# A change to a kernel

A Trainium2 kernel in raw Bass. Each change is traced through the code before it is run; then its result is given, and at the end why.

## The inputs

From the reference program:

~~~python
D_MODEL = 2048
BATCH = 1
SEQ = 256
DEPTH = 2
N_MIXERS = 2
N_LAYERS_A = (DEPTH + 1) // 2
N_LAYERS_B = DEPTH // 2
DSA_PATTERNS = ((128, 1), (512, 4), (2048, 16))
DSA_GROUPS = len(DSA_PATTERNS)
DSA_HEADS = 16
DSA_HEAD_DIM = 128
DSA_WIDTH = DSA_HEADS * DSA_HEAD_DIM
DSA_BLOCK = 128
DSA_IN = 3 * DSA_GROUPS * DSA_WIDTH + DSA_WIDTH
MLA_HEADS = 16
MLA_Q_RANK = 512
MLA_KV_RANK = 512
MLA_NOPE = 128
MLA_ROPE = 64
MLA_V = 128
MLA_WIDTH = MLA_HEADS * MLA_V
MLA_IN = MLA_Q_RANK + MLA_KV_RANK + MLA_ROPE + MLA_WIDTH
MLA_QBLOCK = 128
ROPE_THETA = 10000.0
RMS_EPS = 1e-6
LN_EPS = 1e-5
DEEPNORM_ALPHA = (2 * DEPTH) ** 0.25
DEEPNORM_BETA = (8 * DEPTH) ** -0.25
CHUNK = 64
EPS = 1e-6
NEG = -1e30
CONV_K = 4
HD_A = 128
W_A = D_MODEL // 2
H_A = W_A // HD_A
LOOKBACK = 8
BAND = (LOOKBACK + 1) * CHUNK
REL_MAX = 256
H_B = 4
W_B = D_MODEL // 2
HD_B = W_B // H_B
FORGET_BIAS = 3.0
W_C = D_MODEL // 2
N_BLK_C = 8
BLK_C = W_C // N_BLK_C
C_RG = 8.0
HD_D = 128
def setup_inputs(seed=0):
    out = dict(first_inputs(seed))
    for name, value in second_inputs(seed + 1).items():
        if name != "x":
            out[name + "_2"] = value
    return out
def setup_inputs(seed=0):
    import zlib
    import numpy as np
    out = dict(_drawn_inputs(seed))
    spreads = {}
    factors = {'mla_q_norm': 8.0,
     'mla_kv_norm': 8.0,
     'ev_qn_gain_2': 8.0,
     'ev_kn_gain_2': 8.0,
     'ev_rel_bias_2': 4.734,
     'od_conv_c_b_2': 4.293,
     'od_gate_b_2': 6.961,
     'od_onorm_2': 3.558}
    for name, (base, spread) in spreads.items():
        noise = np.random.default_rng([zlib.crc32(name.encode()), seed]).standard_normal(out[name].shape)
        drawn = base * np.exp(spread * noise) if base else spread * noise
        out[name] = jnp.asarray(drawn.astype(out[name].dtype))
    for name, factor in factors.items():
        out[name] = (out[name] * factor).astype(out[name].dtype)
    return out
~~~

## The kernel

This version passes the check below. Parts that the changes do not touch are left out, as marked.

~~~python
from contextlib import ExitStack
import math
import numpy as np
import concourse.bass as bass
import concourse.mybir as mybir
F32 = mybir.dt.float32
F32R = mybir.dt.float32r
I32 = mybir.dt.int32
ALU = mybir.AluOpType
ACT = mybir.ActivationFunctionType
AX = mybir.AxisListType
P = 128
D = 2048
S = 256
TB = S // P
KT = D // P
N = 512
# ... lines 18 to 20 left out
DEPTH = 2
ALPHA = (2 * DEPTH) ** 0.25
LN_EPS = 1e-5
EPS = 1e-6
THETA = 10000.0
# ... lines 26 to 31 stand in the diff
LAST_UNITS = ((0, 0), (0, 1), (0, 2), (1, 0), (1, 1), (1, 2), (0, 3), (1, 3))
EARLY = (6, 4, 6, 6)
# ... lines 34 to 42 left out
    def up(self, name):
        assert self.names[self.n % len(self.names)] == name, (name, self.names[self.n % len(self.names)])
        self.n += 1
        return self.sem, 1
    def at(self, turn, name):
        return self.sem, turn * len(self.names) + self.place[name] + 1
# ... lines 49 to 103 left out
def bc(ap, dim, n):
    u = ap.unsqueeze(dim)
    shape = list(u.shape)
    shape[dim] = n
    return u.broadcast_to(shape)
def row(v, n):
    return bass.AP(v.tensor, v.offset, [[0, P], [1, n]])
def flat(v):
    return v.rearrange("p a b -> p (a b)")
def build_program(nc, a, out, layers=(0, 1, 2, 3)):
    assert tuple(layers) == (0, 1, 2, 3)
    ctx = ExitStack()
    with ctx:
        def sb(name, shape, dt=F32):
            return ctx.enter_context(nc.sbuf_tensor(name, shape, dt))
        def marks(name, names):
            return Marks(ctx.enter_context(nc.semaphore(name)), names)
# ... lines 121 to 123 left out
        whi = sb("whi", [P, 4, 2, N], F32R)
        wlo = sb("wlo", [P, 4, 2, N], F32R)
        xx = sb("xx", [P, 2, KT, S], F32R)
        xh, xl = xx[:, 0], xx[:, 1]
        x = sb("x", [P, TB, D])
        y = sb("y", [P, TB, D])
        ident = sb("ident", [P, P])
        ones = sb("ones", [P, P])
        nhalf = sb("nhalf", [P, 64])
        small = sb("small", [P, 256])
        stats = sb("stats", [P, TB, 4, 6])
        mv = sb("mv", [P, TB, 2])
        rstd = sb("rstd", [P, TB])
        hrstd = sb("hrstd", [P, TB])
        vec = sb("vec", [P, 256])
# ... lines 139 to 142 left out
        ps = ctx.enter_context(nc.psum_tensor("ps", [P, 8, N], F32))
# ... lines 144 to 156 left out
        hi_done, lo_done, half_done = sem("hi_done"), sem("lo_done"), sem("half_done")
        x_in = [sem(f"x_in{q}") for q in range(4)]
        rows_in = [sem(f"rows_in{q}") for q in range(4)]
        first_in = [sem(f"first_in{h}") for h in range(4)]
        x_out = [sem(f"x_out{q}") for q in range(5)]
        vec_in, tab_in = sem("vec_in"), [sem("pos_in"), sem("inv_in")]
# ... lines 163 to 169 stand in the diff
        m0_g = marks("m0_g", "iota zero first0 first1 band0 band1 same1 same2")
        m0_d = marks("m0_d", "bits0 low0 high0 bits1 low1 high1")
# ... lines 172 to 180 stand in the diff
        hd_a = marks("hd_a", "exp pt")
# ... lines 182 to 257 left out
        class L2:
            HA, W, HB, DB = 8, 1024, 4, 256
            c = Carve()
            bias, braw = c(8, 3 * P), c(8, 3 * P)
# ... lines 262 to 307 left out
        class L3:
# ... lines 309 to 326 left out
            rlow = flat(lane[1].E)[:, S:2 * S]
            rg, rone = flat(lane[1].E)[:, 0:S], flat(lane[1].TRN)[:, 0:S]
            w, w_out = a["od_w_in_2"][0], a["od_w_out_2"][0]
        LNC = Carve(WORK - 2 * D)
# ... lines 331 to 336 stand in the diff
                ("lam", a["od_lambda_2"][0].rearrange("(c p) -> c p", p=P), 8),
                ("ev", a["ev_norm_2"][0].rearrange("(c p) -> c p", p=P), 16),
                ("od", a["od_norm_2"][0].rearrange("(c p) -> c p", p=P), 16),
# ... lines 340 to 353 stand in the diff
        def x_there(layer, g):
            if layer == 0:
                return x_in[g // 2], 16 * TB
            return ln_d.at(layer - 1, f"x{g}") if layer < 3 else add_d.at(2, f"add{(0, 1, 2, 4)[g // 2]}")
# ... lines 358 to 372 left out
        def by_heads(w, p, n):
            places = [(e * P, e * n, P) for e in range(2)] + [(S + e * (n - P), e * n + P, n - P) for e in range(2)]
# ... lines 375 to 409 left out
        def out_bank(s):
            return 2 * (s % 2)
# ... lines 412 to 455 left out
        nothing = iter(())
# ... lines 457 to 460 left out
        def sync(sp):
            first = [half_ for _, halves in list(weights())[0:2] for half_ in halves]
            for q in range(4):
# ... lines 464 to 466 left out
                dst, src = first[q]
# ... lines 468 to 498 left out
        def tensor(pe):
            half = [0]
            def unit(side, k0, n, bank, start, stop, fine=False, then=None):
                for s in range(2):
                    h = half[0]
                    pe.wait_ge(lo_done, h + 1)
                    for l in range(2):
                        k = k0 + 2 * s + l
                        hi, lo = whi[:, h % 4, l, 0:n], wlo[:, h % 4, l, 0:n]
                        for tb in range(TB):
# ... lines 509 to 512 left out
                            if l == 1 and tb == TB - 1:
                                m.then_inc(half_done, 1)
# ... lines 515 to 521 left out
                    if not fine:
                        next(side, None)
            def block_by_rows(side, bank, wait_x):
                for u in range(2):
# ... lines 526 to 532 stand in the diff
                            k = 8 * u + 4 * s + t
                            for c in range(2):
                                cols = slice(c * P, (c + 1) * P)
# ... lines 536 to 544 left out
                        m.then_inc(half_done, 1)
                        half[0] += 1
                        next(side, None)
            def few_columns(side, n, bank, layer=None, between=None):
                for s in range(2):
                    h = half[0]
                    pe.wait_ge(lo_done, h + 1)
                    both_, hi = few_both(h, n), few_high(h, n)
# ... lines 553 to 559 stand in the diff
                        if k == 0:
                            m = pe.matmul(ps[0:n, bank, 0:S], hi[:, t], xl[:, k, :], start=False, stop=False)
                        if t == 7:
                            m.then_inc(half_done, 1)
# ... lines 564 to 568 left out
            def project(side, n, bank, fine=False, then=None):
                for j in range(4):
                    unit(side, 4 * j, n, bank, j == 0, j == 3, fine, then and then(j))
# ... lines 572 to 575 left out
            def keep_warm(n, bank):
                for _ in range(n):
                    pe.matmul(ps[:, bank, 0:P], ident[:, :], ident[:, :], start=True, stop=True)
            def turn_x(layer, groups=range(8)):
                for g in groups:
# ... lines 581 to 606 stand in the diff
                        turn_x(layer, (g + 2,))
            def turning_x(layer):
                def then(j):
                    return (lambda: turn_x(layer, (2 * j, 2 * j + 1))) if j < 3 else None
                return then
# ... lines 612 to 617 left out
            def turning_y(layer, ready):
                def then(j):
                    def turn():
                        for i in (2 * j, 2 * j + 1):
                            if i < EARLY[layer]:
                                if i >= 2:
                                    pe.wait_ge(*yt_d.at(8 * layer + i - 2, "lo"))
# ... lines 625 to 633 stand in the diff
                            k = k0 + 2 * s + l
                            hi, lo = whi[:, h % 4, l], wlo[:, h % 4, l]
# ... lines 636 to 647 stand in the diff
                        turn_y(layer, i, *rest)
# ... lines 649 to 652 left out
                pe.wait_ge(*yt_d.at(8 * layer + EARLY[layer] - 1, "lo"))
                for u, (s, m) in enumerate(LAST_UNITS):
                    if u < 3 or u == 6:
                        pe.wait_ge(*yt_d.at(8 * layer + 2 * m + 1, "lo"))
                    if (u, s) in ((0, 0), (3, 1)):
                        pe.wait_ge(*free[s])
                    unit(side, 4 * QUARTERS[layer][m], N, out_bank(s), m == 0, m == 3, fine, {0: more, 4: late}.get(u))
                for s in range(2):
                    pe.wait_ge(*add_d.at(layer, f"add{s}"))
# ... lines 662 to 670 stand in the diff
                scores().then_inc(*hd_p.up("sc"))
                yield from turns(gap)
                pe.wait_ge(*hd_a.at(h, "exp"))
                turned().then_inc(*hd_p.up("tp"))
# ... lines 675 to 681 left out
            def tables():
# ... lines 683 to 685 left out
                pe.transpose(ps[:, 7, P:2 * P], vrows[:, 1, :], ident[:, :]).then_inc(*setup_p.up("vec"))
# ... lines 687 to 695 left out
            def heads0(pair):
                yield
                for hh in range(2):
# ... lines 699 to 705 left out
                    def turned():
                        for b in range(8):
                            m = pe.transpose(flat4[:, b * P:(b + 1) * P], L0.sm[:, b // 4, b % 4 * P:(b % 4 + 1) * P], ident[:, :])
                        return m
# ... lines 710 to 746 left out
            def unit_of_heads(side, kind):
                for s in range(2):
                    h = half[0]
                    pe.wait_ge(lo_done, h + 1)
                    for l in range(2):
                        k = 4 * kind + 2 * s + l
                        first, last = s + l == 0, s + l == 2
                        for g in range(2 if kind else 3):
                            o = ps[:, 2 * kind + g // 2, g % 2 * S:(g % 2 + 1) * S]
                            hi, lo = whi[:, h % 4, l, g * P:(g + 1) * P], wlo[:, h % 4, l, g * P:(g + 1) * P]
# ... lines 757 to 783 left out
                    def turned():
                        for b in range(3):
                            m = pe.transpose(ps[:, Q + 1, b * P:(b + 1) * P], L1.sm[:, b * P:(b + 1) * P], ident[:, :])
                        return m
# ... lines 788 to 856 left out
                    def turned():
                        for b in range(3):
                            m = pe.transpose(ps[:, Q + 1, b * P:(b + 1) * P], L2.sm[:, b * P:(b + 1) * P], ident[:, :])
                        return m
# ... lines 861 to 1054 left out
            def delta_gates():
# ... lines 1056 to 1058 left out
                pe.transpose(ps[:, Q + 1, 16:32], L3.rdec[0:16, P:S], ident[0:16, 0:16]).then_inc(*dg_p.up("cols"))
                yield from turns(16)
                pe.wait_ge(*dg_d.at(0, "gg"))
                pe.transpose(ps[0:8, Q + 2, 0:P], L3.gg[:, 0], ident[:, :])
                pe.transpose(ps[0:8, Q + 2, P:S], L3.gg[:, 1], ident[:, :]).then_inc(*dg_p.up("rg"))
                yield from turns(8)
                pe.wait_ge(*dg_d.at(0, "dec1"))
# ... lines 1066 to 1072 stand in the diff
                    qk3_a.at(2, "qk"), v3_a.at(1, "v"), qk3_a.at(3, "qk"), z3_d.at(0, "z"), z3_d.at(1, "z")]
            for n in range(12):
                pe.wait_ge(*free[n])
                project(side, N, 2 * (n % 2), fine=True,
                        then=turning_y(3, [[z3_d.at(2, "mul")], [], [], [], [], []]) if n == 11 else None)
            last_product(3, side, [yt_d.at(29, "lo"), z3_d.at(3, "z")], [], [z3_d.at(3, "mul")], fine=True)
        def scalar(act):
            half = [0]
            def split(h):
                if h >= 2 * len(widths):
                    return
                u = h // 2
                if h < 4:
                    act.wait_ge(first_in[h], 16)
                else:
                    act.wait_ge(raw_in[u % 4], loaded[u + 4])
                if h >= 4:
                    act.wait_ge(half_done, h - 3)
                n = widths[u]
                act.copy(whi[:, h % 4, :, 0:n] if n > FEW else few_high(h, n),
                         whole_half(raw[:, u % 4, 2 * (h % 2):2 * (h % 2) + 2], n)).then_inc(hi_done, 1)
# ... lines 1094 to 1103 left out
            def unit(side, fine=False, then=None):
                for s in range(2):
                    for step in range(3 if fine else 1):
                        if step == (1 if fine else 0):
                            split(half[0] + AHEAD)
                        next(side, None)
                    half[0] += 1
                    if fine:
                        next(side, None)
                    if s == 1 and then is not None:
                        then()
                    if not fine:
                        next(side, None)
            def few_columns(side, between=None):
                for s in range(2):
# ... lines 1119 to 1122 left out
                    if s == 0 and between is not None:
                        between()
            def project(side, fine=False, then=None):
                for j in range(4):
# ... lines 1127 to 1133 stand in the diff
                        for l in range(2):
                            k = 2 * g + l
                            m = act.activation(xh[:, k, :], ps[:, 4 + g % 4, l * S:(l + 1) * S], ACT.Copy,
                                               scale=vcol(GAINS[layer], 1, k))
                    m.then_inc(*xt_a.up("hi"))
            def turning_x(layer):
                def then(j):
                    return (lambda: turn_x(layer, (2 * j, 2 * j + 1))) if j < 3 else None
                return then
            def turn_y(layer, i):
                place, bank = y_place(layer, i)
                act.wait_ge(*yt_p.at(8 * layer + i, "t"))
                act.copy(in_order(layer, xh, place), turned_back(layer, bank)).then_inc(*yt_a.up("hi"))
# ... lines 1147 to 1154 left out
            def last_product(layer, side, fine=False):
# ... lines 1156 to 1161 left out
                        turn_y(layer, i)
# ... lines 1163 to 1187 stand in the diff
                for tb, w in enumerate(parts):
                    m = act.activation(w, w, ACT.Exp, bias=nb[:, tb:tb + 1], scale=scale, accum_out=den[:, tb:tb + 1])
# ... lines 1190 to 1198 left out
            def gate(turn, src, c, scratch, half_scale=None):
                if half_scale is None:
                    act.activation(y[:, :, c], src, ACT.Copy, scale=0.5).then_inc(*g1_a.up("half"))
                    if turn:
                        act.wait_ge(*g1_d.at(turn - 1, "gate"))
                    act.activation(scratch, src, ACT.Tanh, scale=0.5).then_inc(*g1_a.up("tanh"))
# ... lines 1205 to 1212 left out
            def scaled(dst, src):
                for tb in range(TB):
                    m = act.activation(dst(tb), src(tb), ACT.Copy, scale=rstd[:, tb:tb + 1])
                return m
# ... lines 1217 to 1223 stand in the diff
                        m.then_inc(*rms_a.up("sq"))
# ... lines 1225 to 1630 left out
        def vector(dve):
            half = [0]
            def split(h):
                if h >= 2 * len(widths):
                    return
                dve.wait_ge(hi_done, h + 1)
                n = widths[h // 2]
                hi = whi[:, h % 4, :, 0:n] if n > FEW else few_high(h, n)
                dve.tensor_tensor(wlo[:, h % 4, :, 0:n] if n > FEW else few_low(h, n),
                                  whole_half(raw[:, h // 2 % 4, 2 * (h % 2):2 * (h % 2) + 2], n),
                                  hi.bitcast(F32), ALU.subtract).then_inc(lo_done, 1)
# ... lines 1642 to 1650 left out
            def unit(side, fine=False, then=None):
                for s in range(2):
                    for step in range(3 if fine else 1):
                        if step == (2 if fine else 0):
                            split(half[0] + AHEAD)
                        next(side, None)
                    half[0] += 1
                    if fine:
                        next(side, None)
                    if s == 1 and then is not None:
                        then()
                    if not fine:
                        next(side, None)
# ... lines 1664 to 1671 left out
            def project(side, fine=False, then=None):
                for j in range(4):
# ... lines 1674 to 1680 stand in the diff
                    else:
                        for l in range(2):
                            k = 2 * g + l
                            m = dve.scalar_tensor_tensor(out=xl[:, k, :], in0=ps[:, 4 + g % 4, l * S:(l + 1) * S],
                                                         scalar=vcol(GAINS[layer], 1, k), in1=xh[:, k, :].bitcast(F32),
                                                         op0=ALU.mult, op1=ALU.subtract)
                    m.then_inc(*xt_d.up("lo"))
            def turning_x(layer):
                def then(j):
                    return (lambda: turn_x(layer, (2 * j, 2 * j + 1))) if j < 3 else None
                return then
            def turn_y(layer, i):
                place, bank = y_place(layer, i)
                dve.wait_ge(*yt_a.at(8 * layer + i, "hi"))
                dve.tensor_tensor(in_order(layer, xl, place), turned_back(layer, bank),
                                  in_order(layer, xh, place).bitcast(F32), ALU.subtract).then_inc(*yt_d.up("lo"))
# ... lines 1697 to 1704 left out
            def last_product(layer, side, alpha, fine=False):
# ... lines 1706 to 1712 left out
                def add(q):
                    b = out_bank(q)
                    c = slice(q * N, (q + 1) * N)
# ... lines 1716 to 1721 stand in the diff
                        dve.wait_ge(*add_d.at(layer, f"add{q}"))
                        for tb in range(TB):
# ... lines 1724 to 1805 stand in the diff
                if h:
# ... lines 1807 to 1811 left out
                dve.tensor_scalar(nb, mx, -scale, None, ALU.mult).then_inc(*hd_d.up("nb"))
# ... lines 1813 to 1825 left out
            def squares(layer):
                yield from turns(6)
                dve.wait_ge(*rms_a.at(layer - 2, "sq"))
                dve.tensor_scalar(rstd[:, :], small[:, 0:2], 1.0 / D, EPS, ALU.mult, ALU.add).then_inc(*rms_d.up("mean"))
                dve.wait_ge(*rms_g.at(layer - 2, "pow"))
                dve.tensor_scalar(hrstd[:, :], rstd[:, :], 0.5, None, ALU.mult).then_inc(*rms_d.up("half"))
# ... lines 1832 to 1844 left out
                dve.tensor_scalar(L0.kk, L0.ang, 1 / two_pi, magic, ALU.mult, ALU.add).then_inc(*rope_d.up("k0"))
# ... lines 1846 to 1864 left out
            def masks(i, dil):
                dve.wait_ge(*(m0_d.at(0, "high0") if i else m0_g.at(0, "zero")))
# ... lines 1867 to 1871 left out
            def tables():
# ... lines 1873 to 1881 left out
                cosines()
# ... lines 1883 to 1888 stand in the diff
                    dve.wait_ge(*s0_d.at(pair, f"sum{n}"))
# ... lines 1890 to 2062 left out
                dve.tensor_tensor(L2.gif, L2.gif, bc(L2.ifb, 1, TB), ALU.add).then_inc(*mg_d.up("bias"))
# ... lines 2064 to 2203 left out
            def delta(pair):
# ... lines 2205 to 2208 left out
                KINDS = (("q", v.QT), ("k", v.KT), ("v", v.VT))
# ... lines 2210 to 2351 left out
                dve.tensor_scalar(L3.hgb, vcol("gb", 16), 0.5, None, ALU.mult).then_inc(*c3_d.up("gb"))
# ... lines 2353 to 2388 left out
        def gpsimd(pool):
# ... lines 2390 to 2399 left out
            pool.memset(L0.mask, 0.0).then_inc(*m0_g.up("zero"))
            pool.wait_ge(*m0_g.at(0, "zero"))
# ... lines 2402 to 2416 left out
            for pair in range(8):
                for n in range(6):
# ... lines 2419 to 2423 left out
                    pool.tensor_tensor(L0.t1, L0.h[:, n], bc(L0.cosa, 1, 2), ALU.mult).then_inc(*p0_g.up(f"cos{n}"))
            def layer_norm(layer, last_head):
# ... lines 2426 to 2433 stand in the diff
            pool.memset(L1.kpt[0], 0.0)
            pool.memset(L1.kpt[1], 0.0).then_inc(*m1_g.up("pad"))
            pool.wait_ge(*m1_g.at(0, "zero"))
# ... lines 2437 to 2439 left out
            pool.tensor_tensor(small[:, 4:8], small[:, 4:8], nhalf[:, 0:4], ALU.pow).then_inc(*la_g.up("pow"))
            for quad in range(4):
                pool.wait_ge(*e1_a.at(quad, "out2"))
                pool.wait_ge(*(p1_d.at(quad - 1, "r") if quad else la_d.at(0, "k")))
                pool.tensor_tensor(L1.t1, L1.qr, bc(L1.cost, 1, 2), ALU.mult).then_inc(*p1_g.up("cos"))
            layer_norm(1, 31)
            pool.wait_ge(*ln_d.at(1, "x7"))
# ... lines 2447 to 2450 left out
            pool.memset(L2.maskt, 0.0).then_inc(*c2_g.up("zero"))
            pool.wait_ge(*c2_g.at(0, "zero"))
# ... lines 2453 to 2461 left out
            pool.tensor_tensor(rstd[:, :], rstd[:, :], nhalf[:, 0:TB], ALU.pow).then_inc(*rms_g.up("pow"))
            for pair in range(4):
                pool.wait_ge(*p2_d.at(pair, "mean"))
                pool.tensor_tensor(small[:, 56:64], small[:, 56:64], nhalf[:, 0:8], ALU.pow).then_inc(*p2_g.up("pow"))
# ... lines 2466 to 2484 left out
            pool.tensor_tensor(rstd[:, :], rstd[:, :], nhalf[:, 0:TB], ALU.pow).then_inc(*rms_g.up("pow"))
# ... lines 2486 to 2503 left out
                pool.tensor_tensor(sc[:, 0:8], sc[:, 0:8], nhalf[:, 0:8], ALU.pow).then_inc(*dg.up("pow"))
# ... lines 2505 to 2547 left out
~~~

## The check

Each version is built for the chip and then run in the instruction-level simulator with its race detector on. The run must end, and the outputs must be finite and agree with the reference within bounds. A version can fail by a data race, a semaphore race, a deadlock, NaN or inf, wrong values, a read of memory that it has not written, or a refusal by the build. The simulator fills memory that was never written with NaN and refuses most reads of bytes that still belong to an earlier tile.

## Change 1, to the kernel above

~~~diff
--- before.py
+++ after.py
@@ -26,6 +26,7 @@
 Q = 4
 AHEAD = 3
 FEW = 64
+PARTS = 3
 IN_ORDER = tuple(range(KT // 2))
 ORDERS = (IN_ORDER, (4, 5, 6, 7, 0, 1, 2, 3), IN_ORDER, IN_ORDER)
 QUARTERS = ((0, 1, 2, 3), (2, 3, 0, 1), (0, 1, 2, 3), (0, 1, 2, 3))
@@ -163,7 +164,7 @@
         ln_in, l2_in, l3_in = [sem("lng_in"), sem("lnb_in")], [sem("relb_in"), sem("ifb_in")], \
             [sem("gw_in"), sem("alog_in"), sem("dtb_in"), sem("onorm_in")]
         const = marks("const", "zero ident ones nhalf")
-        setup_d = marks("setup_d", "zero vec")
+        setup_d = marks("setup_d", "zero vec gain bias")
         setup_p = marks("setup_p", "vec")
         rope_d = marks("rope_d", "pos ang*2 k0 k1 r*3 lim rc gt sub end")
         rope_a, rope_p = marks("rope_a", "raw tab"), marks("rope_p", "tab")
@@ -172,9 +173,10 @@
         xt_p, xt_a, xt_d = marks("xt_p", "t"), marks("xt_a", "hi"), marks("xt_d", "lo")
         yt_p, yt_a, yt_d = marks("yt_p", "t"), marks("yt_a", "hi"), marks("yt_d", "lo")
         add_d, out_p = marks("add_d", "add*5"), marks("out_p", "half")
-        st_d = marks("st_d", "stats aggr var h")
-        ln_g, ln_a, ln_d = marks("ln_g", "pow"), marks("ln_a", "q*3"), \
-            marks("ln_d", "g0 x0 g1 x1 g2 x2 g3 x3 g4 x4 g5 x5 g6 x6 g7 x7")
+        st_d = marks("st_d", "stats0 aggr0 var0 h0 stats1 aggr1 var1 h1")
+        xt_t = marks("xt_t", "f")
+        ln_g, ln_a, ln_d = marks("ln_g", "pow0 pow1 gain bias"), marks("ln_a", "n00 n10 n20 n01 n11 n21 q*3"), \
+            marks("ln_d", "g3 x3 g4 x4 g5 x5 g6 x6 g7 x7")
         rms_a, rms_g, rms_d = marks("rms_a", "sq"), marks("rms_g", "pow"), marks("rms_d", "mean half")
         hd_p = marks("hd_p", "sc tp pv")
         hd_d = marks("hd_d", "mx nb rden fin")
@@ -331,6 +333,8 @@
         ln_gain, ln_bias = LNC(D), LNC(D)
         vrows = y[:, 0, 0:2 * P].rearrange("p (g c) -> p g c", g=2)
         rows = [("cd", a["od_conv_d_w_2"][0].rearrange("j (c p) -> (j c) p", p=P), 96),
+                *((f"{kind}{layer}", a[f"ln_{kind}"][layer - 1][0:PARTS * S].rearrange("(c p) -> c p", p=P), 2 * PARTS)
+                  for layer in (1, 2) for kind in "gb"),
                 ("cw", a["od_conv_c_w_2"][0].rearrange("j (c p) -> (j c) p", p=P), 32),
                 ("cb", a["od_conv_c_b_2"][0].rearrange("(c p) -> c p", p=P), 8),
                 ("gb", a["od_gate_b_2"][0].rearrange("(c p) -> c p", p=P), 16),
@@ -340,14 +344,29 @@
                 ("qn", a["ev_qn_gain_2"], 1), ("kn", a["ev_kn_gain_2"], 1),
                 ("mq", a["mla_q_norm"][0].rearrange("(c p) -> c p", p=P), 4),
                 ("mk", a["mla_kv_norm"][0].rearrange("(c p) -> c p", p=P), 4)]
+        FIRST_ROWS = 96 + 8 * PARTS
         places, at = {}, 0
         for name, _, n in rows:
-            places[name] = P * (at >= 96) + at - 96 * (at >= 96)
+            places[name] = P * (at >= FIRST_ROWS) + at - FIRST_ROWS * (at >= FIRST_ROWS)
             at += n
         VEC_IN = 16 * len(rows)
         def vcol(name, n, k=0):
             return vec[:, places[name] + k:places[name] + k + n]
         GAINS = {2: "ev", 3: "od"}
+        def part_gain(layer, k):
+            return vcol("g1", 1, k) if layer == 1 else small[:, 96 + k:97 + k]
+        def part_bias(layer, k):
+            return vcol("b1", 1, k) if layer == 1 else small[:, 104 + k:105 + k]
+        def xt_turn(layer, g, tb=None):
+            if layer in (1, 2):
+                return (8, 19)[layer - 1] + (g + PARTS if tb is None else PARTS * tb + g)
+            return g if layer == 0 else 30 + g
+        def exact(g, tb):
+            o = (PARTS * tb + g) * S
+            return y[:, 0, o:o + S].rearrange("p (l t) -> p l t", l=2)
+        def part_of_bank(g, tb, l):
+            o = tb * S + l * P
+            return ps[:, 4 + g, o:o + P]
         tokens = [slice(tb * P, (tb + 1) * P) for tb in range(TB)]
         def head_scales(h):
             return [small[:, 16 + 8 * (h % 4) + 2 * i:18 + 8 * (h % 4) + 2 * i] for i in range(4)]
@@ -526,7 +545,7 @@
                     for s in range(2):
                         h = half[0]
                         if wait_x:
-                            pe.wait_ge(*xt_d.at(2 * h + 1, "lo"))
+                            pe.wait_ge(*xt_d.at(xt_turn(0, 2 * h + 1), "lo"))
                         pe.wait_ge(lo_done, h + 1)
                         hi, lo = block_half(whi[:, h % 4]), block_half(wlo[:, h % 4])
                         for t in range(4):
@@ -553,7 +572,7 @@
                     for t in range(8):
                         k = 8 * s + t
                         if layer is not None and k % 2 == 0:
-                            pe.wait_ge(*xt_d.at(8 * layer + k // 2, "lo"))
+                            pe.wait_ge(*xt_d.at(xt_turn(layer, k // 2), "lo"))
                         if k:
                             pe.matmul(ps[0:n, bank, 0:S], hi[:, t], xl[:, k, :], start=False, stop=False)
                         m = pe.matmul(ps[0:low_at(n) + n, bank, 0:S], both_[:, t], xh[:, k, :], start=k == 0, stop=k == KT - 1)
@@ -581,26 +600,51 @@
                     if layer in (1, 2) or g % 2 == 0:
                         pe.wait_ge(*x_there(layer, g))
                     if g >= 4:
-                        pe.wait_ge(*xt_d.at(8 * layer + g - 4, "lo"))
+                        if layer in (1, 2) and g - 4 < PARTS:
+                            pe.wait_ge(*xt_d.at(xt_turn(layer, g - 4, 1), "lo"))
+                        else:
+                            pe.wait_ge(*xt_d.at(xt_turn(layer, g - 4), "lo"))
                     four(4 + g % 4, lambda l, tb: x[:, tb, (2 * g + l) * P:(2 * g + l + 1) * P]).then_inc(*xt_p.up("t"))
+            def turn_part(layer, g, tb):
+                pe.wait_ge(*ln_a.at(layer - 1, f"n{g}{tb}"))
+                for l in range(2):
+                    k = 2 * g + l
+                    m = pe.transpose(part_of_bank(g, tb, l), x[:, tb, k * P:(k + 1) * P], ident[:, :])
+                m.then_inc(*xt_p.up("t"))
             def first_slab(layer):
-                keep_warm(14, 7)
-                turn_x(layer, (0,))
-                keep_warm(6, 7)
-                for g in range(8):
+                def three(h, g, l, tb):
+                    k = 2 * g + l
+                    o, hi, lo = ps[:, tb, :], whi[:, h % 4, l], wlo[:, h % 4, l]
+                    pe.matmul(o, xh[:, k, tokens[tb]], hi, start=k == 0, stop=False)
+                    pe.matmul(o, xh[:, k, tokens[tb]], lo, start=False, stop=False)
+                    return pe.matmul(o, xl[:, k, tokens[tb]], hi, start=False, stop=k == KT - 1)
+                for g in range(PARTS):
+                    h = half[0] + g
+                    pe.wait_ge(*xt_d.at(xt_turn(layer, g, 0), "lo"))
+                    pe.wait_ge(lo_done, h + 1)
+                    three(h, g, 0, 0)
+                    if g == 2:
+                        turn_part(layer, 0, 1)
+                    three(h, g, 1, 0)
+                    if g == 0:
+                        turn_part(layer, 2, 0)
+                turn_part(layer, 1, 1)
+                for g in range(PARTS):
+                    pe.wait_ge(*xt_d.at(xt_turn(layer, g, 1), "lo"))
+                    three(half[0], g, 0, 1)
+                    three(half[0], g, 1, 1).then_inc(half_done, 1)
+                    half[0] += 1
+                    if g == 0:
+                        turn_part(layer, 2, 1)
+                    else:
+                        turn_x(layer, (g + 2,))
+                for g in range(PARTS, 8):
                     h = half[0]
-                    pe.wait_ge(*xt_d.at(8 * layer + g, "lo"))
+                    pe.wait_ge(*xt_d.at(xt_turn(layer, g), "lo"))
                     pe.wait_ge(lo_done, h + 1)
                     for l in range(2):
-                        k = 2 * g + l
-                        hi, lo = whi[:, h % 4, l], wlo[:, h % 4, l]
                         for tb in range(TB):
-                            o = ps[:, tb, :]
-                            pe.matmul(o, xh[:, k, tokens[tb]], hi, start=k == 0, stop=False)
-                            pe.matmul(o, xh[:, k, tokens[tb]], lo, start=False, stop=False)
-                            m = pe.matmul(o, xl[:, k, tokens[tb]], hi, start=False, stop=k == KT - 1)
-                        if k == 0:
-                            turn_x(layer, (1,))
+                            m = three(h, g, l, tb)
                     m.then_inc(half_done, 1)
                     half[0] += 1
                     if g < 6:
@@ -625,9 +669,9 @@
                                 turn_y(layer, i, *ready[i])
                     return turn
                 return then
-            def last_unit(k0, bank):
+            def last_units(k0, bank, layer):
                 for tb in range(TB):
-                    for s in range(2):
+                    for s in range(4):
                         h = half[0] + s
                         pe.wait_ge(lo_done, h + 1)
                         for l in range(2):
@@ -636,12 +680,14 @@
                             o = ps[:, bank + tb, :]
                             pe.matmul(o, xh[:, k, tokens[tb]], hi, start=False, stop=False)
                             pe.matmul(o, xh[:, k, tokens[tb]], lo, start=False, stop=False)
-                            m = pe.matmul(o, xl[:, k, tokens[tb]], hi, start=False, stop=s + l == 2)
+                            m = pe.matmul(o, xl[:, k, tokens[tb]], hi, start=False, stop=k == KT - 1)
+                            if tb and l == 0 and s >= 2:
+                                turn_part(layer + 1, s - 2, 0)
                         if tb:
                             m.then_inc(half_done, 1)
                     if tb == 0:
                         m.then_inc(*out_p.up("half"))
-                half[0] += 2
+                half[0] += 4
             def last_product(layer, side, free, rest, ended, fine=False):
                 def more():
                     for i in range(EARLY[layer], 6):
@@ -662,9 +708,9 @@
                     if layer == 2 or s == 0:
                         project(nothing, N, out_bank(s), fine=fine, then=turning_x(3) if s else None)
                         continue
-                    for j in range(3):
+                    for j in range(2):
                         unit(nothing, 4 * j, N, out_bank(s), j == 0, False, fine)
-                    last_unit(12, out_bank(s))
+                    last_units(8, out_bank(s), layer)
             def attend(h, scores, turned, pv, gap, last):
                 if h:
                     pe.wait_ge(*hd_a.at(h - 1, "pt"))
@@ -1066,7 +1112,7 @@
                 pe.transpose(ps[:, Q + 2, 0:8], L3.rdec[0:8, 0:P], ident[0:8, 0:8])
                 pe.transpose(ps[:, Q + 2, 8:16], L3.rdec[0:8, P:S], ident[0:8, 0:8]).then_inc(*dg_p.up("dcol"))
                 yield
-            pe.wait_ge(*xt_d.at(8 * 3 + 4, "lo"))
+            pe.wait_ge(*xt_d.at(xt_turn(3, 4), "lo"))
             few_columns(nothing, 16, Q, 3, between=lambda: turn_x(3, (6, 7)))
             side = lanes(delta_gates, delta, lru, lambda n: nothing)
             free = [add_d.at(2, "add2"), add_d.at(2, "add4"), x3_a.at(0, "x"), x3_a.at(1, "x"), qk3_a.at(0, "qk"), v3_a.at(0, "v"), qk3_a.at(1, "qk"),
@@ -1127,7 +1173,7 @@
                     unit(side, fine, then and then(j))
             def turn_x(layer, groups=range(8)):
                 for g in groups:
-                    act.wait_ge(*xt_p.at(8 * layer + g, "t"))
+                    act.wait_ge(*xt_p.at(xt_turn(layer, g), "t"))
                     if layer < 2:
                         m = act.copy(xh[:, 2 * g:2 * g + 2, :], ps[:, 4 + g % 4, :].rearrange("p (l t) -> p l t", l=2))
                     else:
@@ -1163,25 +1209,58 @@
                 for u in range(8):
                     unit(side, fine, {0: more, 4: late}.get(u))
                 for s in range(2):
-                    project(nothing, fine, turning_x(3) if layer == 2 and s else None)
+                    if layer >= 2 or s == 0:
+                        project(nothing, fine, turning_x(3) if layer == 2 and s else None)
+                        continue
+                    for j in range(2):
+                        unit(nothing, fine)
+                    split(half[0] + AHEAD)
+                    half[0] += 4
             def first_slab(layer):
-                def normalise(q, tb):
-                    v = x[:, tb, q * N:(q + 1) * N]
+                def normalised(tb, c):
+                    v = x[:, tb, c]
                     return act.activation(v, v, ACT.Identity, bias=hrstd[:, tb:tb + 1], scale=rstd[:, tb:tb + 1])
-                act.wait_ge(*st_d.at(layer - 1, "h"))
-                normalise(1, 0)
-                turn_x(layer, (0,))
-                normalise(1, 1).then_inc(*ln_a.up("q0"))
-                normalise(2, 0)
-                normalise(2, 1).then_inc(*ln_a.up("q1"))
-                normalise(3, 0)
-                turn_x(layer, (1,))
-                normalise(3, 1).then_inc(*ln_a.up("q2"))
+                def part(g, tb):
+                    normalised(tb, slice(g * S, (g + 1) * S)).then_inc(*ln_a.up(f"n{g}{tb}"))
+                def quarter(q):
+                    for tb in range(TB):
+                        m = normalised(tb, slice(max(q * N, PARTS * S), (q + 1) * N))
+                    m.then_inc(*ln_a.up(f"q{q - 1}"))
+                def turned(g, tb):
+                    act.wait_ge(*xt_p.at(xt_turn(layer, g, tb), "t"))
+                    for dst in (exact(g, tb), xh[:, 2 * g:2 * g + 2, tokens[tb]])[tb:]:
+                        for l in range(2):
+                            k = 2 * g + l
+                            m = act.activation(dst[:, l], part_of_bank(g, tb, l), ACT.Identity,
+                                               bias=part_bias(layer, k), scale=part_gain(layer, k))
+                    m.then_inc(*xt_a.up("hi"))
+                split(half[0])
+                act.wait_ge(*st_d.at(layer - 1, "h0"))
+                act.wait_ge(*setup_d.at(0, "bias"))
+                part(0, 0)
+                split(half[0] + 1)
+                part(1, 0)
+                turned(0, 0)
+                turned(1, 0)
+                part(2, 0)
+                split(half[0] + 2)
+                turned(2, 0)
+                act.wait_ge(*st_d.at(layer - 1, "h1"))
+                part(0, 1)
+                part(1, 1)
+                turned(0, 1)
+                part(2, 1)
+                turned(1, 1)
+                quarter(1)
                 for g in range(8):
                     split(half[0] + AHEAD)
                     half[0] += 1
-                    if g < 6:
+                    if g == 0:
+                        turned(2, 1)
+                    elif g < 6:
                         turn_x(layer, (g + 2,))
+                    if g < 2:
+                        quarter(g + 2)
             def attend(h, parts, scale, pt, tbank, gap, last):
                 mx, nb, den, rden = head_scales(h)
                 act.wait_ge(*hd_d.at(h, "nb"))
@@ -1217,7 +1296,9 @@
             def squares(layer):
                 for tb in range(TB):
                     if tb == 0:
-                        for g in range(1, 8, 2):
+                        if layer == 2:
+                            act.wait_ge(*ln_g.at(1, "bias"))
+                        for g in range(3 if layer == 2 else 1, 8, 2):
                             act.wait_ge(*x_there(layer, g))
                     m = act.activation(y[:, tb], x[:, tb], ACT.Square, accum_out=small[:, tb:tb + 1])
                     if tb == TB - 1:
@@ -1674,7 +1755,7 @@
                     unit(side, fine, then and then(j))
             def turn_x(layer, groups=range(8)):
                 for g in groups:
-                    dve.wait_ge(*xt_a.at(8 * layer + g, "hi"))
+                    dve.wait_ge(*xt_a.at(xt_turn(layer, g), "hi"))
                     if layer < 2:
                         m = dve.tensor_tensor(xl[:, 2 * g:2 * g + 2, :], ps[:, 4 + g % 4, :].rearrange("p (l t) -> p l t", l=2),
                                               xh[:, 2 * g:2 * g + 2, :].bitcast(F32), ALU.subtract)
@@ -1716,6 +1797,8 @@
                     dve.wait_ge(half_done, half[0])
                     if layer == 0:
                         dve.wait_ge(rows_in[q], 16)
+                    elif layer < 3 and q < 2:
+                        dve.wait_ge(*ln_g.at(layer - 1, "bias"))
                     dve.scalar_tensor_tensor(out=x[:, :, c], in0=x[:, :, c], scalar=alpha, in1=ps[:, b:b + 2, :],
                                              op0=ALU.mult, op1=ALU.add).then_inc(*add_d.up(f"add{q}"))
                     if alpha != 1.0:
@@ -1724,82 +1807,89 @@
                             m = dve.bn_stats(stats[:, tb, q], x[:, tb, c])
                 def last_add():
                     c = slice(3 * N, D)
-                    if layer == 0:
-                        dve.wait_ge(rows_in[3], 16)
                     for tb in range(TB):
-                        if tb == 0 and layer != 2:
-                            dve.wait_ge(*out_p.at(min(layer, 2), "half"))
-                        else:
-                            dve.wait_ge(half_done, half[0])
+                        dve.wait_ge(half_done, half[0])
                         dve.scalar_tensor_tensor(out=x[:, tb, c], in0=x[:, tb, c], scalar=alpha, in1=ps[:, out_bank(3) + tb, :],
                                                  op0=ALU.mult, op1=ALU.add).then_inc(*add_d.up(f"add{3 + tb}"))
-                        if alpha != 1.0:
-                            dve.wait_ge(*add_d.at(layer, f"add{3 + tb}"))
-                            m = dve.bn_stats(stats[:, tb, 3], x[:, tb, c])
-                    if alpha != 1.0:
-                        m.then_inc(*st_d.up("stats"))
                 for u in range(8):
                     unit(side, fine, {0: more, 4: late, 6: lambda: add(0), 7: lambda: add(1)}.get(u))
                 project(nothing, fine)
                 add(2)
-                if layer == 2:
-                    project(nothing, fine, turning_x(3))
+                if layer >= 2:
+                    project(nothing, fine, turning_x(3) if layer == 2 else None)
                     last_add()
                     return
-                for j in range(3):
+                for j in range(2):
                     unit(nothing, fine)
                 split(half[0] + AHEAD)
-                half[0] += 2
-                last_add()
+                half[0] += 4
             def first_slab(layer):
                 turn = layer - 1
                 def columns(g):
                     return slice(g * S, (g + 1) * S)
-                def centred(g):
-                    for tb in range(TB):
-                        v = x[:, tb, columns(g)]
-                        m = dve.scalar_tensor_tensor(out=v, in0=v, scalar=mv[:, tb, 0:1], in1=ln_gain[:, columns(g)],
-                                                     op0=ALU.subtract, op1=ALU.mult)
-                    m.then_inc(*ln_d.up(f"g{g}"))
-                def scaled(g):
-                    dve.wait_ge(*ln_d.at(turn, f"g{g}"))
-                    for tb in range(TB):
-                        v = x[:, tb, columns(g)]
-                        m = dve.scalar_tensor_tensor(out=v, in0=v, scalar=rstd[:, tb:tb + 1], in1=ln_bias[:, columns(g)],
-                                                     op0=ALU.mult, op1=ALU.add)
-                    m.then_inc(*ln_d.up(f"x{g}"))
+                def measured(tb):
+                    c = slice(3 * N, D)
+                    if tb == 0:
+                        dve.wait_ge(*out_p.at(turn, "half"))
+                    else:
+                        dve.wait_ge(half_done, half[0])
+                    if turn == 0:
+                        dve.wait_ge(rows_in[3], 16)
+                    dve.scalar_tensor_tensor(out=x[:, tb, c], in0=x[:, tb, c], scalar=ALPHA, in1=ps[:, out_bank(3) + tb, :],
+                                             op0=ALU.mult, op1=ALU.add).then_inc(*add_d.up(f"add{3 + tb}"))
+                    dve.wait_ge(*add_d.at(turn, f"add{3 + tb}"))
+                    dve.bn_stats(stats[:, tb, 3], x[:, tb, c]).then_inc(*st_d.up(f"stats{tb}"))
+                    dve.wait_ge(*st_d.at(turn, f"stats{tb}"))
+                    dve.bn_aggr(mv[:, tb, :], flat(stats[:, tb])).then_inc(*st_d.up(f"aggr{tb}"))
+                    dve.wait_ge(*st_d.at(turn, f"aggr{tb}"))
+                    dve.tensor_scalar(rstd[:, tb:tb + 1], mv[:, tb, 1:2], LN_EPS, None, ALU.add).then_inc(*st_d.up(f"var{tb}"))
+                def shift(tb):
+                    dve.wait_ge(*ln_g.at(turn, f"pow{tb}"))
+                    dve.scalar_tensor_tensor(out=hrstd[:, tb:tb + 1], in0=mv[:, tb, 0:1], scalar=-1.0, in1=rstd[:, tb:tb + 1],
+                                             op0=ALU.mult, op1=ALU.mult).then_inc(*st_d.up(f"h{tb}"))
+                def turned(g, tb):
+                    n = xt_turn(layer, g, tb)
+                    if tb:
+                        dve.wait_ge(*xt_p.at(n, "t"))
+                        for l in range(2):
+                            k = 2 * g + l
+                            m = dve.tensor_scalar(exact(g, tb)[:, l], part_of_bank(g, tb, l), part_gain(layer, k), part_bias(layer, k),
+                                                  ALU.mult, ALU.add)
+                        m.then_inc(*xt_t.up("f"))
+                        dve.wait_ge(*xt_t.at(PARTS * turn + g, "f"))
+                    dve.wait_ge(*xt_a.at(n, "hi"))
+                    dve.tensor_tensor(xl[:, 2 * g:2 * g + 2, tokens[tb]], exact(g, tb),
+                                      xh[:, 2 * g:2 * g + 2, tokens[tb]].bitcast(F32), ALU.subtract).then_inc(*xt_d.up("lo"))
                 def gain_and_bias(g):
                     v = x[:, :, columns(g)]
                     dve.wait_ge(*ln_a.at(turn, f"q{g // 2 - 1}"))
                     dve.tensor_tensor(v, v, bc(ln_gain[:, columns(g)], 1, TB), ALU.mult).then_inc(*ln_d.up(f"g{g}"))
                     dve.wait_ge(*ln_d.at(turn, f"g{g}"))
                     dve.tensor_tensor(v, v, bc(ln_bias[:, columns(g)], 1, TB), ALU.add).then_inc(*ln_d.up(f"x{g}"))
-                dve.wait_ge(*st_d.at(turn, "stats"))
-                for tb in range(TB):
-                    m = dve.bn_aggr(mv[:, tb, :], flat(stats[:, tb]))
-                m.then_inc(*st_d.up("aggr"))
-                dve.wait_ge(*st_d.at(turn, "aggr"))
-                dve.tensor_scalar(rstd[:, :], mv[:, :, 1], LN_EPS, None, ALU.add).then_inc(*st_d.up("var"))
+                measured(0)
+                shift(0)
+                split(half[0])
+                split(half[0] + 1)
+                turned(0, 0)
+                measured(1)
+                turned(1, 0)
+                split(half[0] + 2)
+                turned(2, 0)
+                shift(1)
                 for load in ln_in:
                     dve.wait_ge(load, 16 * layer)
-                centred(0)
-                dve.wait_ge(*ln_g.at(turn, "pow"))
-                dve.scalar_tensor_tensor(out=hrstd[:, :], in0=mv[:, :, 0], scalar=-1.0, in1=rstd[:, :],
-                                         op0=ALU.mult, op1=ALU.mult).then_inc(*st_d.up("h"))
-                scaled(0)
-                centred(1)
-                turn_x(layer, (0,))
-                scaled(1)
-                gain_and_bias(2)
-                split(half[0] + AHEAD - 1)
-                turn_x(layer, (1,))
+                turned(0, 1)
+                turned(1, 1)
+                gain_and_bias(3)
                 for g in range(8):
                     split(half[0] + AHEAD)
                     half[0] += 1
-                    if g < 5:
-                        gain_and_bias(g + 3)
-                    if g < 6:
+                    if g == 0:
+                        turned(2, 1)
+                    elif g < 6:
                         turn_x(layer, (g + 2,))
+                    if g < 4:
+                        gain_and_bias(g + 4)
             def attend(h, parts, scale, fin, gap, last):
                 mx, nb, den, rden = head_scales(h)
                 dve.wait_ge(*hd_p.at(h, "sc"))
@@ -1883,6 +1973,10 @@
                 yield from turns(10)
                 dve.wait_ge(*setup_p.at(0, "vec"))
                 dve.tensor_copy(vec[:, :], ps[:, 7, 0:2 * P]).then_inc(*setup_d.up("vec"))
+                dve.wait_ge(*setup_d.at(0, "vec"))
+                n = 2 * PARTS
+                dve.tensor_tensor(small[:, 96:96 + n], vcol("g2", n), vcol("ev", n), ALU.mult).then_inc(*setup_d.up("gain"))
+                dve.tensor_tensor(small[:, 104:104 + n], vcol("b2", n), vcol("ev", n), ALU.mult).then_inc(*setup_d.up("bias"))
                 yield
             def rope0(pair):
                 for n in range(6):
@@ -2426,8 +2520,16 @@
                 pool.wait_ge(*hd_d.at(last_head, "fin"))
                 pool.dma_start(ln_gain, row(a["ln_g"][layer], D)).then_inc(ln_in[0], 16)
                 pool.dma_start(ln_bias, row(a["ln_b"][layer], D)).then_inc(ln_in[1], 16)
-                pool.wait_ge(*st_d.at(layer, "var"))
-                pool.tensor_tensor(rstd[:, :], rstd[:, :], nhalf[:, 0:TB], ALU.pow).then_inc(*ln_g.up("pow"))
+                for tb in range(TB):
+                    pool.wait_ge(*st_d.at(layer, f"var{tb}"))
+                    pool.tensor_tensor(rstd[:, tb:tb + 1], rstd[:, tb:tb + 1], nhalf[:, 0:1], ALU.pow).then_inc(*ln_g.up(f"pow{tb}"))
+                c = slice(0, PARTS * S)
+                for load in ln_in:
+                    pool.wait_ge(load, 16 * (layer + 1))
+                pool.wait_ge(*xt_p.at(xt_turn(layer + 1, PARTS - 1, 1), "t"))
+                pool.tensor_tensor(x[:, :, c], x[:, :, c], bc(ln_gain[:, c], 1, TB), ALU.mult).then_inc(*ln_g.up("gain"))
+                pool.wait_ge(*ln_g.at(layer, "gain"))
+                pool.tensor_tensor(x[:, :, c], x[:, :, c], bc(ln_bias[:, c], 1, TB), ALU.add).then_inc(*ln_g.up("bias"))
             layer_norm(0, 15)
             pool.wait_ge(*ln_d.at(0, "x7"))
             pool.memset(L1.mask, 0.0).then_inc(*m1_g.up("zero"))
~~~

### Trace

1. Hunks in order.
- Constant PARTS = 3.
- setup_d gains "gain bias". st_d is split per token block. New semaphore xt_t. ln_g, ln_a and ln_d are renamed.
- rows gets four entries of 6 rows, and FIRST_ROWS = 120. Helpers: part_gain, part_bias (small 96.. and 104..), xt_turn, exact (in y), part_of_bank (banks 4 to 6).
- PE waits go through xt_turn. New turn_part and a new first_slab on banks 0, 1 and 4 to 7.
- last_unit becomes last_units (four halves, with two turn_part calls), and the call in last_product changes.
- ScalarE: last_product's tail, first_slab, and squares' wait.
- VectorE: add, last_add, last_product's tail, first_slab, and the products into small.
- Pool: pow per block, plus gain and bias on x columns 0:768.

2. Rows: 96 + 4·6 = 120, below 128. The second group starts at column 128, and its members are those that formerly followed the 96. VEC_IN follows len(rows). g1 sits at 96..101, b1 at 102..107, g2 at 108..113, b2 at 114..119. The small products are fed by `vcol("g2", n)` and `vcol("b2", n)`, each with `vcol("ev", n)`, after waiting on "vec". Whether omitted code uses small 96:110 cannot be seen.

3. Does xt_turn agree with the order of increments? Layer 0 gives 0..7. Layer 1 gives 8..13 for the parts and 14..18 for g = 3..7. Layer 2 gives 19..29, and layer 3 gives 30..37. PE emits (0,0) and (1,0) in last_units, then (2,0), (0,1), (1,1), (2,1), 3, 4, 5, 6, 7: eleven in that order. ScalarE's turned and turn_x calls come in the same order, and so do VectorE's. The numbers agree.

4. Marks order. ln_a: part n00, n10, n20, n01, n11, n21, then quarter(1..3) raises q0..q2; nine per layer. st_d: measured(0), h0, measured(1), h1 matches the eight names. ln_d: g3 and x3, then 4..7. ln_g: pow0, pow1, gain, bias. add_d still gets add3 and add4 from measured. No name is out of turn.

5. Does the start of the slab lock up? Let H be half[0] before the last projection of layer 0. Two units split up to H+6, the lone split makes H+7, and half becomes H+8. ScalarE's split(H+8) needs half_done H+5, given by s=0 of last_units at tb=1. split(H+9) needs H+6, given by s=1. PE's s=2 needs n00, which ScalarE raised before split(H+9). s=3 needs n10, raised by part(1,0). VectorE's measured(1) then gets H+8. PE's g=2 needs lo_done H+11 (split H+10), issued on VectorE before turned(2,0). The chain moves for layers 0 and 1.

6. Banks. turn_part(0,1) writes bank 4 after PE has waited for xt_d of (2,0), so ScalarE's reads of bank 4 for tb=0 are over. turn_part(1,1) and (2,1) stand behind the same wait. turn_x(4) reuses bank 4 after `xt_turn(layer, g - 4, 1)`. Banks 0 and 1 against VectorE's read of banks 2 and 3 in measured: disjoint.

7. Do two readers meet in one bank? For tb=1 ScalarE reads part_of_bank into xh, while VectorE, after only `dve.wait_ge(*xt_p.at(n, "t"))`, reads the same bank into exact. The Trainium skill's PSUM page says ScalarE-read with VectorE-read on one bank and quadrant collides on the chip. No write is involved. Whether the simulator's detector counts read against read is not shown, so this remains a possible fault, dependent on timing.

8. y and x. exact reaches column 1536 of 2048. squares writes y only after x_there up to g=7, which VectorE raises after its turned reads. Pool changes x columns 0:768 only after the last part's transpose (`xt_turn(layer + 1, PARTS - 1, 1)`); turn_part transposes run in order on PE, and ScalarE's parts came before them. The next add(0) and add(1) wait for ln_g "bias", and squares waits for it too. Those orders close.

9. Which layers take which tail? ScalarE has `if layer >= 2 or s == 0`, so layer 3 runs a full project. VectorE has `if layer >= 2`, then project and last_add. PE's printed context still says `if layer == 2 or s == 0`. last_product is called with 3 at the end of tensor. So for layer 3, s=1, PE runs two units and then `last_units(8, out_bank(s), layer)` with layer = 3.

10. Follow it. At tb=0 six matmuls per half run and out_p rises. At tb=1, s=0 and s=1 increment half_done. At s=2, l=0, `if tb and l == 0 and s >= 2` holds, so `turn_part(layer + 1, s - 2, 0)` is turn_part(4, 0, 0). It waits on `ln_a.at(layer - 1, "n00")` = ln_a.at(3, "n00"). By `turn * len(self.names) + self.place[name] + 1` this is 3·9 + 0 + 1 = 28. The printed `at` has no bound check.

11. Who raises ln_a? Only first_slab on ScalarE. VectorE's matching first_slab uses turn = layer - 1 with ln loads for layers 1 and 2, and Pool calls layer_norm(0, …) and layer_norm(1, …). That is nine per slab, 18 in all. A wait for 28 can never pass.

12. Consequence: PE stops before the half_done increments of the third and fourth halves. VectorE's last_add for layer 3 executes `dve.wait_ge(half_done, half[0])`, whose count includes these, and stops too. The last output columns are never added. No other engine can release ln_a, so the stop is the same on every schedule.

13. Weighing: the PE wait for 28 against a total of 18 is certain. The read-read meeting of step 7 comes earlier in time but is only possible and may not be counted. The forecast is a run that never ends, stuck in the last projection of layer 3.

Verdict before the run: it deadlocks (chance of passing: 3 in 100).

### Result

The version failed with a data race.

~~~text
PsumBankConflict: PSUM bank conflict (core 0): Activation READ(ps) and the earlier DVE READ(ps) both use PSUM bank 4, partitions 0-31, and nothing orders them: the earlier instruction is DVE instruction #746 and engine Activation is only synchronized with DVE instructions through #744.
Prior Instruction I-18605 : DVE TensorScalarPtr out=[dt.float32@y_set+896:[[4096, 128], [1, 128]]] in=[dt.float32@ps_set+2432:[[4096, 128], [1, 128]], dt.float32@vec_set+97:[[256, 128], [1, 1]], dt.float32@vec_set+103:[[256, 128], [1, 1]]] op0=AluOpType.mult reverse0=False op1=AluOpType.add reverse1=False apply_transpose=False is_tensor_scalar_addr=False is_scalar_tensor_tensor=False is_tensor_tensor_scan=False negate_second_output=False  update:S[xt_t]++1
Current Instruction I-14864 : ACT Activation wait:S[xt_p]>=12 out=[dt.float32r@xx_set+128:[[8192, 128], [1, 128]]] in=[dt.float32@ps_set+2304:[[4096, 128], [1, 128]], dt.float32@vec_set+102:[[256, 128], [1, 1]], dt.float32@vec_set+96:[[256, 128], [1, 1]], 0] func=ActivationFunctionType.Identity 
~~~

## Trying a fix

The message is the meeting of step 7: for tb=1, DVE I-18605 reads `ps` at offset 2432 into `y` and raises `xt_t`, while ACT I-14864 waits only for `xt_p` at 12 and reads the same bank 4 at 2304. The deadlock of steps 9 to 12 also remains: the PE tail must take `layer >= 2`, with `turning_x(3)` for layer 2 alone.

~~~diff
--- before.py
+++ after.py
@@ -706,6 +706,6 @@
                 for s in range(2):
                     pe.wait_ge(*add_d.at(layer, f"add{s}"))
-                    if layer == 2 or s == 0:
-                        project(nothing, N, out_bank(s), fine=fine, then=turning_x(3) if s else None)
+                    if layer >= 2 or s == 0:
+                        project(nothing, N, out_bank(s), fine=fine, then=turning_x(3) if layer == 2 and s else None)
                         continue
                     for j in range(2):
@@ -1851,5 +1851,5 @@
                     n = xt_turn(layer, g, tb)
                     if tb:
-                        dve.wait_ge(*xt_p.at(n, "t"))
+                        dve.wait_ge(*xt_a.at(n, "hi"))
                         for l in range(2):
                             k = 2 * g + l
~~~

VectorE now reads each tb=1 bank after ScalarE's increment of `xt_a`, which itself follows the PE transpose. The same wait already stood later in `turned`, and between the two places only `xt_t` is raised, for which VectorE alone waits, so no cycle is added, and all three parts are covered. PE then runs full projections for layer 3, matching both other engines, and `out_p` is raised only for layers 0 and 1. The risk left is a hidden user of `small` columns 96 to 109 or of `y`. Chance of passing: 80 in 100.

The patched version passed the check.

The run confirms that the patched version passes; it was not run on a chip. The patch cures the fault and keeps the change; at tb=1 it gives up the overlap of VectorE's `tensor_scalar` with ScalarE's activations on the same bank. The PE hunk was not tested alone. The try says that the PE tail "must take `layer >= 2`": that is one way, and any layer 3 tail without `turn_part`, such as the removed `last_unit`, avoids the hang too.

## Why change 1 failed

The deciding rule is in the Trainium skill's PSUM page, and the check agrees with it: two engines on one bank and quadrant collide even when both read. There `PSUM_COLLISION` was measured on trn2 and colliding reads mostly returned wrong data. A chip would be harmed whenever the reads overlap; this kernel was not run there.

Before the change VectorE's `turn_x` waited for `xt_a` before it read the bank, so ScalarE's read was over.

The trace in hindsight. Step 7 found the pair, then discounted it: "No write is involved. Whether the simulator's detector counts read against read is not shown". The page it cited includes reads against reads, and the printed waits order neither read before the other. Step 13 then ranked this as "only possible", although the check fails on a PSUM bank pair that nothing orders, whatever the timing, and layer 1 comes long before layer 3.

Steps 9 to 12 hold by the code: they describe a real second fault, a hang in layer 3. The failing run stopped before it, so no run showed it. The patched version does not have it: PE takes a full `project` in layer 3, as ScalarE and VectorE do, and calls no `turn_part` there.

To carry over. When a change makes a second engine read a PSUM bank on the same producer semaphore as the first, look for a wait between the two readers; by the PSUM page two reads at once of one bank and quadrant collide too. Rank an unordered pair reached in an early layer above a certain hang in a later one.
